# A change to a kernel

A Trainium2 kernel in raw Bass. Each change is traced through the code before it is run; then its result is given, and at the end why.

## The inputs

From the reference program:

~~~python
D_MODEL = 1024
BATCH = 1
SEQ = 512
DEPTH = 1
HEAD_DIM = 64
SB_HEADS = 8
SB_WIDTH = SB_HEADS * HEAD_DIM
RW_HEADS = 8
RW_WIDTH = RW_HEADS * HEAD_DIM
DECAY_LORA = 64
ICLR_LORA = 64
GATE_LORA = 160
N_BRANCHES = 2
SHIFT_WIDTH = 3 * RW_WIDTH + DECAY_LORA + ICLR_LORA + GATE_LORA
IN_COLS = 3 * SB_WIDTH + SHIFT_WIDTH + N_BRANCHES * D_MODEL
N_GROUPS = 4
EXPERTS_PER_GROUP = 8
N_EXPERTS = N_GROUPS * EXPERTS_PER_GROUP
TOP_K_IN_GROUP = 2
D_EXPERT = 512
Q_BLOCK = 128
NORM_EPS = 1e-6
GN_EPS = 64e-5
L2_EPS = 1e-12
kernel_name = 'hybrid_stickbreak_rwkv7_hmoe_block'
_drawn_inputs = setup_inputs
def setup_inputs(seed: int = 0) -> dict:
    key = jax.random.key(seed)
    ks = jax.random.split(key, 32)
    f32 = jnp.float32
    L = DEPTH
    def nrm(k, shape, scale):
        return jax.random.normal(k, shape, f32) * scale
    return {
        'x': nrm(ks[0], (BATCH, SEQ, D_MODEL), 1.0),
        'c': nrm(ks[1], (BATCH, D_MODEL), 1.0),
        'w_mod': nrm(ks[2], (L, D_MODEL, 6 * D_MODEL), 0.5 * D_MODEL ** -0.5),
        'b_mod': nrm(ks[3], (L, 6 * D_MODEL), 0.01),
        'norm_gains': 1.0 + nrm(ks[4], (L, 4, D_MODEL), 0.02),
        'w_in': nrm(ks[5], (L, D_MODEL, IN_COLS), D_MODEL ** -0.5),
        'gate_bias': nrm(ks[6], (L, N_BRANCHES * D_MODEL), 0.01),
        'shift_mu': jax.random.uniform(ks[7], (L, SHIFT_WIDTH), f32),
        'w0': nrm(ks[8], (L, RW_WIDTH), 0.5),
        'w_decay_up': nrm(ks[9], (L, DECAY_LORA, RW_WIDTH), 0.5 * DECAY_LORA ** -0.5),
        'a0': nrm(ks[10], (L, RW_WIDTH), 0.1),
        'w_iclr_up': nrm(ks[11], (L, ICLR_LORA, RW_WIDTH), ICLR_LORA ** -0.5),
        'w_gate_up': nrm(ks[12], (L, GATE_LORA, RW_WIDTH), GATE_LORA ** -0.5),
        'k_k': 0.85 + nrm(ks[13], (L, RW_WIDTH), 0.05),
        'k_a': 1.0 + nrm(ks[14], (L, RW_WIDTH), 0.05),
        'r_k': nrm(ks[15], (L, RW_HEADS, HEAD_DIM), 0.1),
        'lnx_w': 1.0 + nrm(ks[16], (L, RW_WIDTH), 0.02),
        'lnx_b': nrm(ks[17], (L, RW_WIDTH), 0.01),
        'w_o_sb': nrm(ks[18], (L, SB_WIDTH, D_MODEL), SB_WIDTH ** -0.5),
        'w_o_rw': nrm(ks[19], (L, RW_WIDTH, D_MODEL), RW_WIDTH ** -0.5),
        'w_out': nrm(ks[20], (L, D_MODEL, D_MODEL), D_MODEL ** -0.5),
        'w_group': nrm(ks[21], (L, D_MODEL, N_GROUPS), D_MODEL ** -0.5),
        'w_router': nrm(ks[22], (L, D_MODEL, N_EXPERTS), D_MODEL ** -0.5),
        'w_up1': nrm(ks[23], (L, N_EXPERTS, D_MODEL, D_EXPERT), D_MODEL ** -0.5),
        'w_up3': nrm(ks[24], (L, N_EXPERTS, D_MODEL, D_EXPERT), D_MODEL ** -0.5),
        'w_down': nrm(ks[25], (L, N_EXPERTS, D_EXPERT, D_MODEL), D_EXPERT ** -0.5),
    }
def setup_inputs(seed=0):
    import zlib
    import numpy as np
    out = dict(_drawn_inputs(seed))
    spreads = {}
    factors = {'gate_bias': 7.372, 'k_k': 4.407, 'lnx_w': 3.122, 'lnx_b': 8.0}
    for name, (base, spread) in spreads.items():
        noise = np.random.default_rng([zlib.crc32(name.encode()), seed]).standard_normal(out[name].shape)
        drawn = base * np.exp(spread * noise) if base else spread * noise
        out[name] = __import__('jax').numpy.asarray(drawn.astype(out[name].dtype))
    for name, factor in factors.items():
        out[name] = (out[name] * factor).astype(out[name].dtype)
    return out
~~~

## The kernel

This version passes the check below. Parts that the changes do not touch are left out, as marked.

~~~python
from contextlib import ExitStack
import numpy as np
import concourse.bass as bass
from concourse import mybir
F32 = mybir.dt.float32
F32R = mybir.dt.float32r
I32 = mybir.dt.int32
ALU = mybir.AluOpType
ACT = mybir.ActivationFunctionType
AX = mybir.AxisListType.X
P = 128
T = 512
# ... lines 13 to 16 left out
FT = W // P
HD = 64
NH = 8
C = 64
NCH = T // C
# ... lines 22 to 41 left out
_widths = [("ident", 128), ("ones", 128), ("eps", 4), ("ntri", 128), ("nones", 128), ("blk", 128), ("before", 128),
           ("strictU", 64), ("inclU", 64), ("eye", 64), ("lvlL", 6 * 64), ("lvlU", 6 * 64),
# ... lines 44 to 62 left out
def constants():
# ... lines 64 to 79 left out
    put("eye", r == c)
# ... lines 81 to 83 left out
    put("lvlU", np.concatenate([level(k, c, r) for k in range(6)], 1))
# ... lines 85 to 91 left out
def build(nc, x, c, w_mod, b_mod, gains, w_in, gate_bias, shift_mu, w0, w_decay_up, a0, w_iclr_up, w_gate_up,
# ... lines 93 to 95 left out
    with ctx:
# ... lines 97 to 149 left out
        idx_i = sb("idx_i", [P, MAXB], I32)
        idx_now = sb("idx_now", [P, NSET], I32)
        nblk_i = sb("nblk_i", [1, 24], I32)
        ps = ctx.enter_context(nc.psum_tensor("ps", [P, 8, 512], F32))
        psf = ps[:, :, :].rearrange("p b n -> p (b n)")
        def K(name):
            a, w = CONST[name]
            return cst[:, a:a + w]
# ... lines 158 to 160 left out
        def S(i, n=1):
# ... lines 162 to 164 left out
        eps_rms, eps_gn, one, nowhere = (K("eps")[:, i:i + 1] for i in range(4))
# ... lines 166 to 172 left out
        s_MT, s_X, s_XT, s_Mak, s_Mrb, s_Mrk, s_W = 10, 11, 12, 14, 3, 7, 6
# ... lines 174 to 180 left out
        chk = {i: arena[:, i, :].rearrange("p (f c t) -> p f c t", f=FT, c=NCH)
               for i in (s_MT, s_X, s_XT, s_Mak, s_Mrb, s_Mrk, s_W, s_B, s_Kd)}
# ... lines 183 to 278 left out
        gram_done, gram_evac, invw_done, invw_evac, invx_done, invx_evac, invt_done, invt_evac = (sem(n) for n in (
            "gram_done", "gram_evac", "invw_done", "invw_evac", "invx_done", "invx_evac", "invt_done", "invt_evac"))
# ... lines 281 to 342 left out
        before = {}
# ... lines 344 to 614 left out
        def _(act):
# ... lines 616 to 649 left out
            def weight_upper(n):
# ... lines 651 to 654 left out
                A(upper(n), chunk(name, KD)[:, ks, cols], ACT.Copy).then_inc(w_rounded, 1)
            weight_upper(0)
            weight_upper(1)
            for k in range(KD):
# ... lines 659 to 667 left out
                A(h_hi[:, k, :], h_first[:, k, :], ACT.Copy).then_inc(h_rounded, 1)
# ... lines 669 to 677 left out
            for n in range(N_RW):
                if n >= 2:
                    act.wait_ge(shifted, n - 1)
                evac(raw[0:32 if n == 2 else P, n % 2, 1:T + 1], ACT.Copy)
# ... lines 682 to 691 left out
            for f in range(FT):
                evac(S4(s_g)[:, f, :], ACT.Copy)
            act.wait_ge(cum_ready, 1)
            A(S(s_P), S(s_cum), ACT.Exp, scale=-DECAY)
            A(S(s_Pi), S(s_cum), ACT.Exp, scale=DECAY)
            A(S(s_sig), S(s_sig), ACT.Exp, scale=-DECAY).then_inc(exps_ready, 1)
            weight_upper(N_RW + 3)
            act.wait_ge(kk_max, FT)
            link(A(S(s_kk2), S(s_kk2), ACT.Ln))
            A(S(s_kk2), S(s_kk2), ACT.Exp, scale=-0.5).then_inc(rn_ready, 1)
            for f in range(FT):
                weight_upper(N_RW + 4 + f)
                evac(S4(s_q)[:, f, :], ACT.Copy, scale=HD ** -0.5)
            for f in range(FT):
                weight_upper(N_RW + 8 + f)
                evac(S4(s_ka)[:, f, :], ACT.Copy)
            act.wait_ge(tok_src, 1)
            for t in range(NT):
                evac(S4(s_va)[:, t, :], ACT.Copy)
            for n in range(0, 3 * NCH, 2):
                act.wait_ge(tr_done, n + 1)
                cc, dst = n % NCH, tok[(s_Vt, s_Bt, s_Kt)[n // NCH]]
                src = ps[0:64, n % 6, :].rearrange("p (f d) -> p f d", f=FT)
                A(dst[0:64, cc, :, :], src[:, :, 0:64], ACT.Copy)
                A(dst[64:128, cc, :, :], src[:, :, 64:128], ACT.Copy).then_inc(tr_act, 1)
            act.wait_ge(lora_in, 16 * 5)
            A(tri_r[:, 0, :], K("ntri"), ACT.Copy)
            A(tri_r[:, 1, :], K("nones"), ACT.Copy).then_inc(lora_tri, 1)
            nc.scalar.preload_act_table_set("natural_log_exp_and_others")
            def log_term(h):
                i = h % 2
                act.wait_ge(z_done, h // 2 + 1)
                if h >= 2:
                    act.wait_ge(cum_done, h - 1)
                link(A(l_buf[i], z_of[i], ACT.Abs))
                link(A(l_buf[i], l_buf[i], ACT.Exp, scale=-1.0))
                A(l_buf[i], l_buf[i], ACT.Ln, bias=one).then_inc(log_ready, 1)
            def round_term(h):
                act.wait_ge(sp_masked, h + 1)
                A(sp_hi[h % 2], e_buf[h % 2], ACT.Copy).then_inc(sp_rounded, 1)
            def weights_out(h):
                act.wait_ge(cum_done, h + 1)
                A(e_buf[h % 2], z_of[h % 2], ACT.Exp).then_inc(att_ready, 1)
            def gate_out(n):
                act.wait_ge(mix_done, n + 1)
                kept = merged[:, n, :] if n < 6 else gates_last[:, n - 6, :]
                A(kept, ps[:, 7 - n % 2, :], ACT.Identity, bias=V("gb", n)).then_inc(gs_evac, 1)
            def values_out(p):
                act.wait_ge(av_all, 2 * p + 2)
                A(S4(s_q)[:, p, :], ps[:, 6, :], ACT.Copy).then_inc(ysb_ready, 1)
            for p in range(NH // 2):
                log_term(2 * p)
                log_term(2 * p + 1)
                if p >= 1:
                    values_out(p - 1)
                round_term(2 * p)
                gate_out(2 * p)
                round_term(2 * p + 1)
                weights_out(2 * p)
                weights_out(2 * p + 1)
                gate_out(2 * p + 1)
            values_out(NH // 2 - 1)
            eyeb = K("eye").rearrange("p (o t) -> p o t", o=1).broadcast_to((P, FT * NCH, C))
            for place in (s_X, s_W):
                A(S(place).rearrange("p (g t) -> p g t", t=C), eyeb, ACT.Copy).then_inc(eye_copied, 1)
            act.wait_ge(gs_evac, KD)
            A(merged[:, 0:6, :], merged[:, 0:6, :], ACT.Sigmoid).then_inc(gs_ready, 1)
            act.wait_ge(dve_chunk, 8)
            A(h_kept[:, :, :], h_lo_last[:, :, :].bitcast(F32), ACT.Copy).then_inc(h_rounded, 1)
            act.wait_ge(h_rounded, KD + 1)
            A(merged[:, 6:KD, :], gates_last[:, :, :], ACT.Sigmoid).then_inc(gs_ready, 1)
            def by_parity(a):
                return a.rearrange("p (c h) t -> p h c t", h=2)
# ... lines 765 to 775 stand in the diff
                A(turned(s_XT, HD), turned(s_W, 0), ACT.Copy)
                A(turned(s_XT, 0), turned(s_W, HD), ACT.Copy).then_inc(invt_swap, 1)
            def output_evac(n):
                act.wait_ge(mix_done, KD + n + 1)
                if n >= 2:
                    act.wait_ge(sb_gated, n - 1)
                A(osb[:, n % 2, :], ps[:, 2 + n % 2, :], ACT.Copy).then_inc(osb_evac, 1)
            swap_halves(0)
            swap_halves(1)
            output_evac(0)
            swap_halves(2)
            output_evac(1)
            swap_halves(3)
# ... lines 789 to 794 stand in the diff
                n = i // 2
                hi, lo, whole_ = gate_half(i)
                if i % 4 == 0:
                    arrived(act, f"GR{n // 2}")
                if i % 2 == 0 and n >= 2:
                    act.wait_ge(mix_done, 2 * KD + n - 1)
                A(hi, whole_, ACT.Copy).then_inc(w_rounded, 1)
            gate_upper(0)
            gate_upper(1)
            for b in range(4):
                act.wait_ge(hp_done, 2 * (b // 2) + 2)
                for f0 in range(2):
                    first = 4 * (b // 2) + (b + f0) % 2
                    A(tok[s_H][:, first:first + 3:2, f0::2, :],
                      ps[:, HP_BANK[b], :].rearrange("p (c f d) -> p c f d", c=2, f=FT)[:, :, f0::2, :],
                      ACT.Copy).then_inc(hp_evac, 1)
            act.wait_ge(modc_turned, 1)
            A(shift_row, ps[:, 3, P:P + NG + E], ACT.Copy)
            link(A(prow[0:32, :], ps[0:32, 3, 0:P], ACT.Copy))
            act.dma_start(mod_dram.rearrange("m (f p) -> (m f) p", p=P), prow[0:32, :]).then_inc(rows_moved, 16)
            gate_upper(2)
            gate_upper(3)
            def gate_evac(n):
                act.wait_ge(mix_done, 2 * KD + (n + 1 if n < 6 else KD))
                A(gates_rw[:, n, :], ps[:, 2 + n % 2, :], ACT.Sigmoid, bias=V("gb", KD + n)).then_inc(gr_evac, 1)
            for cc in range(NCH):
                act.wait_ge(sa_done, cc + 1)
                if cc >= 2:
                    act.wait_ge(yc_done, cc - 1)
                A(SAs[:, cc % 2, :].rearrange("p (g b v) -> p g b v", b=2, v=HD),
                  ps[:, 4:6, 256:384].rearrange("p b (g v) -> p g b v", v=HD), ACT.Copy).then_inc(sa_evac, 1)
                act.wait_ge(yc_done, cc + 1)
                for a in (0, HD):
                    A(S4(s_y)[a:a + HD, :, C * cc:C * cc + C],
                      ps[HD - a:2 * HD - a, 7 if cc % 2 else 0, 0:256].rearrange("p (f t) -> p f t", f=FT),
                      ACT.Copy).then_inc(yc_evac, 1)
                for n in range(6):
                    if (KD * n + KD - 1) // GR_PART == cc:
                        gate_evac(n)
                        gate_upper(2 * n + 4)
                        gate_upper(2 * n + 5)
            act.dma_start(x1[:, :, :], x.rearrange("o (t p) n -> p (o t) n", p=P)).then_inc(x_in, 16)
            nc.scalar.preload_act_table_set("natural_log_exp_and_others")
            for f in range(FT):
                act.wait_ge(yrw_mean, f + 1)
                A(S4(s_y2)[:, f, :], S4(s_y)[:, f, :], ACT.Square).then_inc(gn_sq, 1)
            for f in range(FT):
                act.wait_ge(gn_sqsum, f + 1)
                norm = ps[:, GN_BANK[4 + f], :]
                link(A(norm, norm, ACT.Ln, scale=1.0 / HD, bias=eps_gn))
                A(norm, norm, ACT.Exp, scale=-0.5).then_inc(gn_rstd, 1)
            for f in range(FT):
                act.wait_ge(yrw_ready, f + 1)
                A(y_hi[f], S4(s_y)[:, f, :], ACT.Copy).then_inc(h_rounded, 1)
            gate_evac(6)
            gate_evac(7)
            nc.scalar.preload_act_table_set("natural_log_exp_and_others")
            def output_weight_upper(half, k):
                A(wo_hi[half][k], chunk(("WO1", "WO0")[half], KD)[:, k, :], ACT.Copy).then_inc(w_rounded, 1)
            arrived(act, "WO1")
            for k in range(KD):
                output_weight_upper(0, k)
                act.wait_ge(merged_ready, k + 1)
                A(m_hi[k], merged[:, k, :], ACT.Copy).then_inc(h_rounded, 1)
            arrived(act, "WO0")
            for k in range(KD):
                if k == 4:
                    act.wait_ge(mix_done, 4 * KD)
                output_weight_upper(1, k)
            for t in range(NT):
                act.wait_ge(y_done, t + 1)
                link(A(squares[:, 0:512], ps[:, t, :], ACT.Square, accum_out=V("ss", t)))
                A(V("ss", t), V("ss", t), ACT.Identity, scale=1.0 / D, bias=eps_rms).then_inc(half_squared, 1)
            for t in range(NT):
# ... lines 869 to 874 left out
                if t == NT - 1:
                    act.wait_ge(x1T_done, NT + 1)
                    A(x1T[:, t % 2, 0:4, :], ps[:, 2, :].rearrange("p (k t) -> p k t", k=4), ACT.Copy).then_inc(x1T_evac, 1)
# ... lines 878 to 880 left out
                if t < NT - 1:
                    act.wait_ge(x1T_done, t + 1)
                    A(x1T[:, t % 2, :, :], psf[:, 1024 * (t % 2):1024 * (t % 2) + D].rearrange("p (k t) -> p k t", k=KD),
                      ACT.Copy).then_inc(x1T_evac, 1)
# ... lines 885 to 887 left out
                link(A(halves_of(h2tok[:, t % 2, :]), by_halves(x1[:, t, :]), ACT.Copy, scale=V("rs", 8 + t)))
# ... lines 889 to 894 left out
            A(hrow[0], ps[:, 0, :], ACT.Copy).then_inc(rows_moved, 1)
# ... lines 896 to 901 left out
            def expert_act(blocks, weight, loaded=None, final=False):
# ... lines 903 to 909 left out
                for a, h in ((0, 0), (HD, 512)):
                    last = A(yo[a:a + HD, h:h + 512], ps[a:a + HD, DOWN_BANK, :], ACT.Copy, scale=weight[a:a + HD, :])
# ... lines 912 to 924 left out
            for t in range(NT):
                if t < 2:
                    A(row_order(x1_rows[t]), in_row_order(x1_stored[t]), ACT.Copy, scale=std2[:, t:t + 1]).then_inc(x1_ready, 1)
# ... lines 928 to 934 left out
        def _(dve):
# ... lines 936 to 1024 left out
            for f in range(FT):
                dve.wait_ge(pa_evac, 15 + f + 1)
                for cc in range(NCH):
                    sl = slice(C * cc, C * cc + C)
                    ins = nc.vector.tensor_tensor_scan(S4(s_cum)[:, f, sl], K("ones")[:, 0:C], S4(s_sig)[:, f, sl], 0.0,
# ... lines 1030 to 1043 left out
            ARv = S(s_AR, 2).rearrange("p (g a t) -> p g a t", a=2, t=C)
            P3 = lambda i: S(i).rearrange("p (g t) -> p g t", t=C)
# ... lines 1046 to 1058 left out
            link(CP(PC[:, :], P3(s_P)[:, :, C - 1]))
            link(TT(S(s_Kd), S(s_k), S(s_Pi), ALU.mult))
            pcb = PC[:, :].rearrange("p (g o) -> p g o", o=1).broadcast_to((P, FT * NCH, C))
# ... lines 1062 to 1074 left out
                CP(dst[0:64, cc, :, :], src[:, :, 0:64])
                CP(dst[64:128, cc, :, :], src[:, :, 64:128]).then_inc(tr_dve, 1)
            def gate_split_early(n):
                up, low, whole_ = gate_parts_early(n)
                arrived(dve, f"GS{n}")
                link(CP(up, whole_))
                TT(low, whole_, up.bitcast(F32), ALU.subtract).then_inc(w_split, 1)
            dve.wait_ge(tr_done, 3 * NCH)
            gate_split_early(0)
            for p in range(NH // 2):
                gate_split_early(2 * p + 1)
                if p >= 1:
                    dve.wait_ge(av_all, 2 * p)
                for i in range(2):
                    dve.wait_ge(log_ready, 2 * p + i + 1)
                    STT(e_buf[i], z_of[i], 0.0, l_buf[i], ALU.max, ALU.add).then_inc(sp_ready, 1)
                for i in range(2):
                    dve.wait_ge(sp_rounded, 2 * p + i + 1)
                    TT(sp_lo[i], e_buf[i], sp_hi[i].bitcast(F32), ALU.subtract).then_inc(sp_split, 1)
                if p < NH // 2 - 1:
                    gate_split_early(2 * p + 2)
                late_chunk(NH // 2 + p)
            modc = V("modc", 0, 32)
            own = eb[:, 0:2048].rearrange("p (j q n) -> p j q n", j=4, q=4)
            dve.wait_ge(av_all, NH)
            for j in range(NH):
                dve.wait_ge(lcol_done, j + 1)
                TT(own[:, j % 4], ps[:, LATE_BANK[j], :].rearrange("p (q n) -> p q n", q=4),
                   K("ident").rearrange("p (o n) -> p o n", o=1).broadcast_to((P, 4, P)), ALU.mult).then_inc(lcol_evac, 1)
                dve.wait_ge(lcol_evac, j + 1)
                ins = nc.vector.tensor_reduce(modc[:, 4 * j:4 * j + 4].rearrange("p (q o) -> p q o", o=1), own[:, j % 4], AX, ALU.add)
            dve.wait_ge(av_all, NH)
            eyeb = K("eye").rearrange("p (o t) -> p o t", o=1).broadcast_to((P, FT * NCH, C))
            link(CP(P3(s_XT), eyeb))
            dve.wait_ge(eye_copied, 2)
            def mk(name, k=0):
                return K(name)[:, 64 * k:64 * k + 64].rearrange("p (o t) -> p o t", o=1).broadcast_to((P, NCH, C))
            def late_columns():
                link(TT(modc, modc, V("bl", 0, 32), ALU.add))
                for m, (plus, gi) in enumerate(((0.0, 0), (0.0, None), (1.0, 1), (0.0, 2))):
                    if gi is not None:
                        ins = STT(V("modc", 8 * m, 8), V("modc", 8 * m, 8), plus, V("gl", 8 * gi, 8), ALU.add, ALU.mult)
                link(ins)
                by_col = lambda m: V("modc", 8 * m, 8).rearrange("p (k o) -> p k o", o=1).broadcast_to((P, KD, NG + E))
                dve.wait_ge(wr_in, 32)
                TT(shift_wr, wr[:, :, :], by_col(1), ALU.mult)
                TT(wr[:, :, :], wr[:, :, :], by_col(2), ALU.mult).then_inc(modc_ready, 1)
            for f in range(FT):
                BA = psf[:, 0:1024].rearrange("p (c a t) -> p c a t", c=NCH, a=2)
                KA = psf[:, 3072:4096].rearrange("p (c a t) -> p c a t", c=NCH, a=2)
                MM = ps[:, 4 + f % 2, :].rearrange("p (c t) -> p c t", c=NCH)
                dve.wait_ge(gram_done, 3 * f + 1)
                TT(chk[s_MT][:, f], BA[:, :, 0, :], mk("strictU"), ALU.mult)
                nc.vector.copy_predicated(chk[s_XT][:, f, f % 2::2], mk("lvlU")[:, 0:NCH // 2].bitcast(I32), BA[:, f % 2::2, 0, :])
                nc.vector.copy_predicated(chk[s_W][:, f, 1 - f % 2::2], mk("lvlU")[:, 0:NCH // 2].bitcast(I32),
                                          BA[:, 1 - f % 2::2, 0, :])
                dve.wait_ge(gram_done, 3 * f + 2)
                TT(chk[s_Mrb][:, f], BA[:, :, 1, :], mk("inclU"), ALU.mult).then_inc(gram_evac, 1)
                nc.vector.copy_predicated(chk[s_X][:, f], mk("lvlL").bitcast(I32), MM).then_inc(gram_evac, 1)
                dve.wait_ge(gram_done, 3 * f + 3)
                if f == 2:
                    dve.wait_ge(gs_ready, 2)
                TT(chk[s_Mak][:, f], KA[:, :, 0, :], mk("strictU"), ALU.mult)
                TT(chk[s_Mrk][:, f], KA[:, :, 1, :], mk("inclU"), ALU.mult).then_inc(gram_evac, 1)
                if f == FT - 1:
                    late_columns()
            def mk4(name, k):
                return K(name)[:, 64 * k:64 * k + 64].rearrange("p (o u t) -> p o u t", o=1, u=1).broadcast_to((P, 2, NCH // 2, C))
            for n in range(5 * FT):
                k, f = n // FT + 1, n % FT
                if k < 5:
                    dve.wait_ge(invx_done, n + 1)
# ... lines 1147 to 1155 stand in the diff
                TT(lo, whole_, hi.bitcast(F32), ALU.subtract).then_inc(w_split, 1)
            PCv = PC[:, :].rearrange("p (f c) -> p f c", c=NCH)
            f4 = lambda a: a.rearrange("p (f v) -> p f v", f=FT)
            pairs = lambda a: a.rearrange("p (g b v) -> p g b v", b=2, v=HD)
            for cc in range(NCH):
                if cc == 0:
                    dve.wait_ge(hp_evac, 8)
                    CP(Zs[:, :], tok[s_H][:, 0, :, :].rearrange("p f v -> p (f v)")).then_inc(zc_evac, 1)
                else:
                    dve.wait_ge(zc_done, cc)
                    dve.wait_ge(sa_done, cc)
                    TT(pairs(Zs), ps[:, 4:6, 0:128].rearrange("p b (g v) -> p g b v", v=HD),
                       tok[s_H][:, cc, :, :].rearrange("p (g b) v -> p g b v", b=2), ALU.add).then_inc(zc_evac, 1)
                if cc < NCH - 1:
                    if cc == 0:
                        dve.wait_ge(st_done, 1)
                        CP(ST[:, 1, :], ps[:, 6, 0:256]).then_inc(st_evac, 1)
                    else:
                        dve.wait_ge(st_evac, cc)
                        pc1 = PCv[:, :, cc:cc + 1].broadcast_to((P, FT, HD))
                        link(TT(f4(SD[:, :]), f4(ST[:, cc % 2, :]), pc1, ALU.mult))
                        dve.wait_ge(st_done, cc + 1)
                        dve.wait_ge(yc_done, cc)
                        TT(ST[:, (cc + 1) % 2, :], SD[:, :], ps[:, 6, 0:256], ALU.add).then_inc(st_evac, 1)
            for f in range(FT):
                dve.wait_ge(gn_sum, f + 1)
                STT(S4(s_y)[:, f, :], ps[:, GN_BANK[f], :], -1.0 / HD, S4(s_y)[:, f, :], ALU.mult, ALU.add).then_inc(yrw_mean, 1)
            for f in range(FT):
                dve.wait_ge(gn_rstd, f + 1)
                y, yn = S4(s_y)[:, f, :], ps[:, GN_BANK[4 + f], :]
                link(TT(yn, y, yn, ALU.mult))
                link(STT(yn, yn, V("lnw", f), S4(s_bonus)[:, f, :], ALU.mult, ALU.add))
                STT(y, yn, V("lnb", f), S4(s_g)[:, f, :], ALU.add, ALU.mult).then_inc(yrw_ready, 1)
            for f in range(FT):
                dve.wait_ge(h_rounded, KD + 1 + f + 1)
                TT(y_lo[:, f, :], S4(s_y)[:, f, :], y_hi[f].bitcast(F32), ALU.subtract).then_inc(h_split[1], 1)
            def merged_lower(k):
                dve.wait_ge(h_rounded, H_ROUNDED + k + 1)
                TT(m_lo[k], merged[:, k, :], m_hi[k].bitcast(F32), ALU.subtract).then_inc(h_split[1], 1)
            dve.wait_ge(sb_gated, KD)
            for n in range(KD):
                dve.wait_ge(gr_evac, max(n + 1, 6))
                dve.wait_ge(mix_done, 3 * KD + n + 1)
                link(TT(gated[:, n % 2, :], gates_rw[:, n, :], ps[:, n % 4, :], ALU.mult))
                TT(merged[:, n, :], merged[:, n, :], gated[:, n % 2, :], ALU.add).then_inc(merged_ready, 1)
                if n:
                    merged_lower(n - 1)
            merged_lower(KD - 1)
            dve.wait_ge(rows_moved, 80)
            dve.wait_ge(x_in, 32)
            for t in range(NT):
                dve.wait_ge(half_squared, t + 1)
                TT(y_late[:, t, :], ps[:, t, :], rows[:, 0, 512:1024], ALU.mult)
            logits = rsc[:, 0:NT * (NG + E)].rearrange("p (t n) -> p t n", t=NT)
            gl, el = logits[:, :, 0:NG], logits[:, :, NG:NG + E]
            bc = lambda a, n: a.broadcast_to((P, a.shape[1], n))
            ident3 = K("ident").rearrange("p (o q) -> p o q", o=1)
            io = K("iota64").rearrange("p (o n) -> p o n", o=1)
            o1 = lambda a: a.rearrange("p (t o) -> p t o", o=1)
            R = rview
            ohg, tmg = R(144, 16, 4), R(160, 16, 4)
            gmax, i_g, m1, m2, i1, i2 = (o1(rt[:, a:a + 4]) for a in (40, 44, 48, 52, 56, 60))
            ml, tme, oh1, oh2, oh = (R(a, 128, 4) for a in (176, 304, 432, 560, 688))
            def logits_out(t):
                dve.wait_ge(logit_done, t + 1)
                return STT(logits[:, t, :], ps[:, 4 + t, 0:NG + E], V("rs", 8 + t), shift_row, ALU.mult, ALU.add)
            def choose(t0):
                t1 = t0 + 2
                of = lambda a: a[:, t0:t1]
                def first_max(vals, n, mx, oh_, tmp, idx):
                    link(TT(of(tmp), of(vals), bc(of(mx), n), ALU.is_lt))
                    link(STT(of(tmp), of(tmp), 64.0, io[:, :, 0:n].broadcast_to((P, 2, n)), ALU.mult, ALU.add))
                    link(nc.vector.tensor_reduce(of(idx), of(tmp), AX, ALU.min))
# ... lines 1229 to 1279 left out
            link(TT(cmp7, cnt.rearrange("p (o e) -> p o e", o=1).broadcast_to((P, 7, E)),
                    K("m64")[:, 1:8].rearrange("p (m o) -> p m o", o=1).broadcast_to((P, 7, E)), ALU.is_gt))
            link(nc.vector.tensor_reduce(nov.rearrange("p (e o) -> p e o", o=1), cmp7.rearrange("p m e -> p e m"), AX, ALU.add))
            link(nc.vector.tensor_tensor_scan(ends, K("ones")[:, 0:E], nov, float(LOOPED), ALU.mult, ALU.add))
# ... lines 1284 to 1295 left out
            link(TT(c7, o1(rk_).broadcast_to((P, N2, 7)),
                    K("m64")[:, 1:8].rearrange("p (o m) -> p o m", o=1).broadcast_to((P, N2, 7)), ALU.is_ge))
# ... lines 1298 to 1308 left out
            for i in range(N2):
                TS(ohb[:, i, :], K("iota64")[:, 0:MAXB], blk_[:, i:i + 1], K("dest")[:, i:i + 1], ALU.is_equal, ALU.mult).then_inc(factor_ready, 1)
# ... lines 1311 to 1321 left out
            def blocks_over():
                ov = ovb
                b18 = K("blk18")[0:1, :].rearrange("p (m o) -> p m o", o=1).broadcast_to((1, MAXO, E))
# ... lines 1325 to 1330 left out
                link(TT(lt6, K("blk18")[0:1, 0:MAXO:NSET], ends[0:1, E - 1:E].broadcast_to((1, MAXO // NSET)), ALU.is_lt))
# ... lines 1332 to 1341 left out
            CP(slot_key, K("slot")[:, 0:NSET]).then_inc(back_step, 1)
# ... lines 1343 to 1395 left out
            for i in range(N2):
                TS(ohw[:, i, :], K("iota64")[:, 0:MAXB], blk_[:, i:i + 1], routf[:, i:i + 1], ALU.is_equal, ALU.mult).then_inc(factor_ready, 1)
# ... lines 1398 to 1404 left out
            def back_rows_last(u):
                b, slot = back[:, u, :], K("slot")[:, NSET + u:NSET + u + 1]
# ... lines 1407 to 1435 left out
        def _(pe):
            mm, tr = nc.tensor.matmul, nc.tensor.transpose
            ident = K("ident")
# ... lines 1439 to 1448 left out
            def mod_columns(i):
                pe.wait_ge(acc_ready, i + 1)
                row, half = EARLY[i] // 2, EARLY[i] % 2
                for k in range(4 * half, 4 * half + 4):
                    last = mm(ps[:, 7, KD * row + k:KD * row + k + 1], acc_e[:, row, P * k:P * k + P], K("ones")[:, 0:1],
                              start=True, stop=True, skip_group_check=True)
# ... lines 1455 to 1525 left out
            for f in range(FT):
# ... lines 1527 to 1530 left out
                mm(ps[:, 6 + f % 2, :], K("blk"), S4(s_kk2)[:, f, :], start=True, stop=True).then_inc(pd_done, 1)
            for n in range(N_RW + 1, len(proj_tiles)):
                project(n)
            def bonus_sums():
                pe.wait_ge(bonus_in, 1)
                for f in range(FT):
                    if f >= 2:
                        pe.wait_ge(bonus_ready, f - 1)
                    mm(ps[:, 6 + f % 2, :], K("blk"), S4(s_bonus)[:, f, :], start=True, stop=True).then_inc(pd_done, 1)
# ... lines 1540 to 1558 left out
            for n in range(3 * NCH):
# ... lines 1560 to 1564 left out
                for f in range(FT):
                    last = tr(ps[0:64, n % 6, P * f:P * f + P], S4(src)[:, f, C * cc:C * cc + C], ident)
# ... lines 1567 to 1569 left out
            def scores(p):
                if p >= 1:
                    pe.wait_ge(att_ready, 2 * p)
                for j in (0, 1, 3, 2):
                    for a in (0, HD):
                        o = (1536 if a else 0) + OFF[j]
                        last = mm(psf[:, o:o + WID[j]], S4(s_ka)[a:a + HD, p, P * j:P * j + P],
                                  S4(s_q)[a:a + HD, p, P * j:T], start=(j != 3), stop=True, skip_group_check=True)
                last.then_inc(z_done, 1)
            def sums(h):
                pe.wait_ge(sp_split, h + 1)
                for j in range(NT):
                    for jj in range(j, NT):
                        o = 1536 * (h % 2) + OFF[j] + P * (jj - j)
                        for sp in (sp_hi[h % 2], sp_lo[h % 2]):
                            last = mm(psf[:, o:o + WID[jj]], tri_r[:, 0 if jj == j else 1, :],
                                      sp[:, OFF[jj]:OFF[jj] + WID[jj]], start=False, stop=True, skip_group_check=True)
                last.then_inc(cum_done, 1)
            def values(p):
                pe.wait_ge(gs_evac, 2 * p + 2)
                pe.wait_ge(att_masked, 2 * p + 2)
                for j in range(NT):
                    for a in (0, HD):
                        h = 2 * p + a // HD
                        last = mm(ps[a:a + HD, 6, P * j:T], S4(s_va)[:, j, HD * h:HD * h + HD],
                                  e_buf[h % 2][:, OFF[j]:OFF[j] + WID[j]], start=(j == 0), stop=(j == NT - 1),
                                  skip_group_check=True)
# ... lines 1597 to 1640 left out
            for p in range(NH // 2):
                scores(p)
                if p >= 1:
                    values(p - 1)
                gate("GS", 2 * p, range(KD), 7)
                ahead = FILL_ATT + (2 if p == 0 else 0)
                gate("GS", 2 * p + 1, range(ahead), 6)
                if p == 0:
                    pe.wait_ge(lora_tri, 2)
                sums(2 * p)
                sums(2 * p + 1)
                gate("GS", 2 * p + 1, range(ahead, KD), 6)
            values(NH // 2 - 1)
            pe.wait_ge(lacc_ready, NH)
            def late_sum(j):
                if j >= 4:
                    earlier = max(i for i in range(j) if LATE_BANK[i] == LATE_BANK[j])
                    pe.wait_ge(lcol_evac, earlier + 1)
                mm(ps[:, LATE_BANK[j], :], K("ones"), acc_l[j], start=True, stop=True).then_inc(lcol_done, 1)
            for j in range(6):
                late_sum(j)
            pe.wait_ge(ysb_ready, FT)
            for f in range(FT):
                def products(src, o):
                    for cc in range(NCH):
                        for a in (0, HD):
                            last = mm(psf[a:a + HD, o + P * cc:o + P * cc + P], chk[src][a:a + HD, f, cc, :],
                                      AR[a:a + HD, f, cc, :, :].rearrange("p a t -> p (a t)"), start=True, stop=True,
                                      skip_group_check=True)
                    last.then_inc(gram_done, 1)
                if f >= 1:
                    if f == 1:
                        pe.wait_ge(lcol_evac, NH)
                    if f in GRAM_FILL:
                        attention_output(GRAM_FILL.index(f), range(FT))
                    pe.wait_ge(gram_evac, 3 * f - 1)
                products(s_B, 0)
                if f == 0:
                    late_sum(6)
                    late_sum(7)
                for cc in range(NCH):
                    for a in (0, HD):
                        last = mm(ps[a:a + HD, 4 + f % 2, C * cc:C * cc + C], AR[a:a + HD, f, cc, 0, :],
                                  chk[s_B][a:a + HD, f, cc, :], start=True, stop=True, skip_group_check=True)
                last.then_inc(gram_done, 1)
                if f >= 1:
                    pe.wait_ge(gram_evac, 3 * f)
                products(s_Kd, 3072)
            pe.wait_ge(gram_evac, 3 * FT)
            for n in range(len(GRAM_FILL), 3):
                attention_output(n, range(FT))
            def other_half(f, cc, a):
                return a if (f + cc) % 2 == 0 else HD - a
            def w_product(n):
                k, f = n // FT + 1, n % FT
                if k > 1:
                    pe.wait_ge(invx_evac, n - FT + 1)
                if n >= 1:
                    pe.wait_ge(invw_evac, n)
                for cc in range(NCH):
                    for a in (0, HD):
                        o = other_half(f, cc, a)
                        last = mm(ps[o:o + HD, cc % 2, C * (cc // 2):C * (cc // 2) + C], chk[s_MT][a:a + HD, f, cc, :],
                                  chk[s_X][a:a + HD, f, cc, :], start=True, stop=True, skip_group_check=True)
                last.then_inc(invw_done, 1)
            def x_product(n):
                f = n % FT
                if n >= 1:
                    pe.wait_ge(invx_evac, n)
                for cc in range(NCH):
                    for a in (0, HD):
                        i = other_half(f, cc, a)
# ... lines 1713 to 1725 stand in the diff
                if n < 5 * FT:
                    w_product(n)
                    attention_output(n // FT + 3, (n % FT,))
                if n >= 1:
                    pe.wait_ge(invw_evac, n)
                    pe.wait_ge(invt_swap, FT)
                    if n - 1 >= FT:
# ... lines 1733 to 1739 stand in the diff
            tr(ps[0:32, 3, 0:P], V("modc", 0, 32), ident)
            for k in range(KD):
                last = mm(ps[:, 3, P:P + NG + E], K("ones"), shift_wr[:, k, :], start=(k == 0), stop=(k == KD - 1),
                          skip_group_check=True)
            last.then_inc(modc_turned, 1)
            for cc in range(NCH):
                at = 256 * (cc % 4 // 2)
                for f in range(FT):
                    bank = HP_BANK[2 * (cc // 4) + (f + cc) % 2]
                    for a in (0, HD):
                        q = other_half(f, cc, a)
                        last = mm(ps[q:q + HD, bank, at + HD * f:at + HD * f + HD], chk[s_Mak][a:a + HD, f, cc, :],
                                  tok[s_Vt][a:a + HD, cc, f, :], start=True, stop=True, skip_group_check=True)
                if cc % 4 == 3:
                    last.then_inc(hp_done, 2)
            fa = [(f, a) for f2 in range(0, FT, 2) for a in (0, HD) for f in (f2, f2 + 1)]
            for cc in range(NCH):
                cur = ST[:, cc % 2, :]
                def gate_part(at):
                    n, k = divmod(GR_PART * cc + at, KD)
                    gate("GR", n, (k, k + 1), 2 + n % 2)
                gate_part(0)
                if cc:
                    pe.wait_ge(st_evac, cc)
                    for f, a in fa:
                        o = other_half(f, cc, a)
                        last = mm(ps[o:o + HD, 4 + f % 2, HD * (f // 2):HD * (f // 2) + HD], AR[a:a + HD, f, cc, 0, :],
                                  cur[a:a + HD, HD * f:HD * f + HD], start=True, stop=True, skip_group_check=True)
                    last.then_inc(zc_done, 1)
                gate_part(2)
                pe.wait_ge(zc_evac, cc + 1)
                for f, a in fa:
                    i = other_half(f, cc, a)
                    last = mm(ps[a:a + HD, 4 + f % 2, 256 + HD * (f // 2):256 + HD * (f // 2) + HD], chk[s_XT][i:i + HD, f, cc, :],
                              Zs[i:i + HD, HD * f:HD * f + HD], start=True, stop=True, skip_group_check=True)
                last.then_inc(sa_done, 1)
                gate_part(4)
                pe.wait_ge(sa_evac, cc + 1)
                sa = SAs[:, cc % 2, :]
                yb = 7 if cc % 2 else 0
                if cc >= 2:
                    pe.wait_ge(yc_evac, 2 * cc - 2)
                if cc == 0:
                    pe.wait_ge(hp_evac, 8)
                for f in range(FT):
                    for step in range(3):
                        for a in (0, HD):
                            if step < 2 and cc < NCH - 1:
                                turn, rows_, cols = (tok[s_Bt], sa, slice(HD * f, HD * f + HD)) if step == 0 else (
                                    tok[s_Kt], tok[s_Vt][:, cc, f, :], slice(0, HD))
                                last = mm(ps[a:a + HD, 6, HD * f:HD * f + HD], turn[a:a + HD, cc, f, :], rows_[a:a + HD, cols],
                                          start=(step == 0), stop=(step == 1), skip_group_check=True)
                                if (f, step, a) == (FT - 1, 1, HD):
                                    last.then_inc(st_done, 1)
                            if step > 0 or cc:
                                turn, moved = ((cur[:, HD * f:HD * f + HD], AR[:, f, cc, 1, :]),
                                               (sa[:, HD * f:HD * f + HD], chk[s_Mrb][:, f, cc, :]),
                                               (tok[s_Vt][:, cc, f, :], chk[s_Mrk][:, f, cc, :]))[step]
                                last = mm(ps[HD - a:2 * HD - a, yb, HD * f:HD * f + HD], turn[a:a + HD], moved[a:a + HD],
                                          start=(step == (0 if cc else 1)), stop=(step == 2), skip_group_check=True)
                last.then_inc(yc_done, 1)
            pe.wait_ge(yc_evac, 2 * NCH)
            for f in range(FT):
                mm(ps[:, GN_BANK[f], :], K("blk"), S4(s_y)[:, f, :], start=True, stop=True).then_inc(gn_sum, 1)
            pe.wait_ge(st_evac, NCH - 1)
            pe.wait_ge(zc_evac, NCH)
            for f in range(FT):
                pe.wait_ge(gn_sq, f + 1)
                pe.wait_ge(yrw_mean, f + 1)
                mm(ps[:, GN_BANK[4 + f], :], K("blk"), S4(s_y2)[:, f, :], start=True, stop=True).then_inc(gn_sqsum, 1)
                gate("GR", 6, (f,), 2)
            gate("GR", 6, range(4, KD), 2)
# ... lines 1812 to 1835 left out
            def router_logits(t):
                pe.wait_ge(x1T_evac, t + 1 if t < NT - 1 else NT + 1)
                for k in range(KD):
                    last = mm(ps[:, 4 + t, 0:NG + E], x1T[:, t % 2, k, :], wr[:, k, :], start=(k == 0),
                              stop=(k == KD - 1), skip_group_check=True)
# ... lines 1841 to 1862 left out
            def idle_products(count):
                for _ in range(count):
                    mm(ps[:, 1, :], K("ones"), cst[:, 0:512], start=True, stop=True, skip_group_check=True)
# ... lines 1866 to 1871 left out
            def ranks(t0):
                pe.wait_ge(oh_ready, t0 // 2 + 1)
                mm(ps[:, 4, E * t0:E * (t0 + 2)], K("before"), oh[:, t0:t0 + 2, :], start=(t0 == 0), stop=False, skip_group_check=True)
                for q in (t0, t0 + 1):
                    last = mm(ps[:, 4, E * (q + 1):E * (NT + 1)].rearrange("p (t e) -> p t e", e=E), K("ones"),
                              oh[:, q:q + 1, :].broadcast_to((P, NT - q, E)), start=False, stop=(q == NT - 1), skip_group_check=True)
# ... lines 1878 to 1897 left out
            def turn_rows(u, count):
                pe.wait_ge(hrow_in[u], count * 16)
                pe.sem_inc(register_pass, 1)
                turned(u)
            def turned(u):
                hv = hrow[u].rearrange("p (q k) -> p k q", k=KD // 2)
                for k in range(KD // 2):
                    last = tr(ps[:, 0, P * k:P * k + P], hv[:, k, :], ident)
                last.then_inc(hg_done, 1)
# ... lines 1907 to 1963 left out
            def key_products():
                for c in range(2):
                    pe.wait_ge(factor_ready, 2 * NT + 2 + c + 1)
                    last = mm(ps[:, BACK_BANK[1] + c, :], K("ones"), key_diag[:, c].rearrange("p t q -> p (t q)"), start=True, stop=True)
                last.then_inc(table_done, 1)
            pe.wait_ge(rows_moved, 16 * 5 + 1)
            turned(0)
# ... lines 1971 to 2024 left out
~~~

## The check

Each version is built for the chip and then run in the instruction-level simulator with its race detector on. The run must end, and the outputs must be finite and agree with the reference within bounds. A version can fail by a data race, a semaphore race, a deadlock, NaN or inf, wrong values, a read of memory that it has not written, or a refusal by the build. The simulator fills memory that was never written with NaN and refuses most reads of bytes that still belong to an earlier tile.

## Change 1, to the kernel above

~~~diff
--- before.py
+++ after.py
@@ -765,11 +765,15 @@
             def w_out_of_psum(n):
                 act.wait_ge(invw_done, n + 1)
                 if n >= FT:
-                    act.wait_ge(invt_done, n - FT + 1)
+                    act.wait_ge(invx_done, n - FT + 1)
                 else:
                     act.wait_ge(invt_swap, n + 1)
                 A(by_parity(chk[s_W][:, n % FT]), ps[:, 0:2, 0:256].rearrange("p h (c t) -> p h c t", t=C),
                   ACT.Copy).then_inc(invw_evac, 1)
+            def turned_out_of_psum(n):
+                act.wait_ge(invt_done, n + 1)
+                A(by_parity(chk[s_XT][:, n % FT]), ps[:, 6:8, 0:256].rearrange("p h (c t) -> p h c t", t=C),
+                  ACT.Copy).then_inc(invt_evac, 1)
             def swap_halves(f):
                 act.wait_ge(gram_evac, 3 * f + 1)
                 turned = lambda i, a: by_parity(chk[i][a:a + HD, f])[:, 1 - f % 2]
@@ -789,6 +793,8 @@
             output_evac(2)
             for n in range(5 * FT):
                 w_out_of_psum(n)
+                if 0 <= n - 2 < 4 * FT:
+                    turned_out_of_psum(n - 2)
                 if n % FT == FT - 1:
                     output_evac(n // FT + 3)
             def gate_upper(i):
@@ -1147,9 +1153,10 @@
                     X_new = ps[:, 4:6, 0:256].rearrange("p h (c t) -> p h c t", t=C)
                     nc.vector.copy_predicated(chk[s_X][:, f].rearrange("p (c h) t -> p h c t", h=2), mk4("lvlL", k).bitcast(I32),
                                               X_new).then_inc(invx_evac, 1)
-                dve.wait_ge(invt_done, n + 1)
-                nc.vector.copy_predicated(chk[s_XT][:, f], mk("lvlU", k).bitcast(I32),
-                                          ps[:, 6 + n % 2, :].rearrange("p (c t) -> p c t", c=NCH)).then_inc(invt_evac, 1)
+                else:
+                    dve.wait_ge(invt_done, n + 1)
+                    nc.vector.copy_predicated(chk[s_XT][:, f], mk("lvlU", k).bitcast(I32),
+                                              ps[:, 4 + n % 2, :].rearrange("p (c t) -> p c t", c=NCH)).then_inc(invt_evac, 1)
             for i in range(2):
                 hi, lo, whole_ = gate_half(i)
                 dve.wait_ge(w_rounded, N_UNITS + i + 1)
@@ -1713,13 +1720,23 @@
                         last = mm(ps[a:a + HD, 4 + cc % 2, C * (cc // 2):C * (cc // 2) + C], chk[s_XT][i:i + HD, f, cc, :],
                                   chk[s_W][i:i + HD, f, cc, :], start=True, stop=True, skip_group_check=True)
                 last.then_inc(invx_done, 1)
+            def turned(n):
+                f = n % FT
+                pe.wait_ge(invx_evac, n + 1)
+                if n >= 1:
+                    pe.wait_ge(invt_evac, n)
+                for cc in range(NCH):
+                    for a in (0, HD):
+                        o = other_half(f, cc, a)
+                        last = mm(ps[o:o + HD, 6 + cc % 2, C * (cc // 2):C * (cc // 2) + C], chk[s_X][a:a + HD, f, cc, :],
+                                  K("eye")[a:a + HD, :], start=True, stop=True, skip_group_check=True)
+                last.then_inc(invt_done, 1)
             def xt_product(n):
                 f = n % FT
-                if n >= 2:
-                    pe.wait_ge(invt_evac, n - 1)
+                pe.wait_ge(*((invx_evac, 4 * FT) if n < 4 * FT + 2 else (invt_evac, n - 1)))
                 for cc in range(NCH):
                     for a in (0, HD):
-                        last = mm(ps[a:a + HD, 6 + n % 2, C * cc:C * cc + C], chk[s_W][a:a + HD, f, cc, :],
+                        last = mm(ps[a:a + HD, 4 + n % 2, C * cc:C * cc + C], chk[s_W][a:a + HD, f, cc, :],
                                   chk[s_XT][a:a + HD, f, cc, :], start=True, stop=True, skip_group_check=True)
                 last.then_inc(invt_done, 1)
             for n in range(5 * FT + 1):
@@ -1733,7 +1750,12 @@
                         pe.wait_ge(invt_evac, n - FT)
                     if n - 1 < 4 * FT:
                         x_product(n - 1)
-                    xt_product(n - 1)
+                        if n >= 2:
+                            turned(n - 2)
+                    else:
+                        if n - 2 < 4 * FT:
+                            turned(n - 2)
+                        xt_product(n - 1)
             pe.wait_ge(invt_evac, 5 * FT)
             pe.wait_ge(osb_evac, KD)
             pe.wait_ge(modc_ready, 1)
~~~

### Trace

1. Hunks in order.
   - ACT `w_out_of_psum`: for n >= FT it waits on `invx_done` instead of `invt_done`.
   - ACT new `turned_out_of_psum(n)`: copies banks 6:8, columns 0:256, into `chk[s_XT]` and increments `invt_evac`.
   - ACT loop: calls it with n - 2, for values 0..15, after `w_out_of_psum(n)`.
   - DVE loop: the XT evacuation runs only for n = 16..19, reads bank 4 + n%2 and increments `invt_evac`.
   - PE new `turned(n)`: X times `eye` into banks 6 and 7, increments `invt_done`. `xt_product` moves to banks 4/5 with a new wait.
   - PE loop: `turned(n - 2)` is inserted; `xt_product` runs only for 16..19.

2. Is the arithmetic the same? `turned` computes X.T @ eye. X at partitions a goes to o = `other_half(f, cc, a)`, and `x_product` reads XT at i = `other_half(f, cc, a)`, so the placement agrees. The matmul writes bank 6 + cc%2, column C*(cc//2). The copy views ps[:, 6:8, 0:256] as p h c t and the destination through `(c h) t -> h c t`, so cc = 2c + h on both sides, shape (128, 2, 4, 64). `eye` fills all 128 rows usefully: the passing code broadcasts `K("eye")` over both halves as the identity start of X and XT. X and XT get mirrored masks (`lvlL`, `lvlU`), so XT after level k is the transpose of X after level k. Level 5 still updates XT by the predicated copy, and the printed lines afterwards read only XT.

3. Operands and names. Stationary X and moving eye both start at partition a and are float32. ACT may read PSUM and write SBUF. The PE block defines `turned` again later as `turned(u)`; Python runs the inversion loop before that second `def`, so its calls get the first function, and `turn_rows` later gets the second. The ACT lambda `turned` is local to `swap_halves`.

4. W reuse. For n = 4, `w_out_of_psum` waits `invx_done` 1, so `x_product(0)` has read W[0]. `xt_product` no longer reads W before level 5. For n = 19 the wait is 16, which is the final count of `invx_done`. W written at n = 16 is read by `xt_product(16)` in PE trip 17 after `invw_evac` 17, and nothing in the loop overwrites it afterwards.

5. X and XT hazards. `turned(0)` waits `invx_evac` 1, so X[0] is new and `x_product(0)` has finished reading XT[0]. ACT writes XT[0] after `invt_done` 1. `x_product(4)` in trip 5 waits `invt_evac` 1. `xt_product(16)` in trip 17 waits 13, which covers the copy for n = 12. DVE overwrites X[0] after `invx_done` 5, issued by PE behind `turned(0)`; the Trainium skill says matmuls start and complete in program order. That closes both directions.

6. Banks. `turned(0)` enters banks 6/7 after PE saw `gram_evac` 12, covering KA. `turned(n)` waits `invt_evac` n, so the preceding copy has left. `xt_product(16)` and `(17)` enter banks 4 and 5 after `invx_evac` 16, the last X evacuation. `xt_product(18)` waits `invt_evac` 17 and `(19)` waits 18. Later users of these banks follow `pe.wait_ge(invt_evac, 5 * FT)` = 20 = 16 + 4. Each matmul has its own columns and single start/stop, so clearing the written bits loses nothing. In `turned` the two row halves of one cc land in opposite partition halves, and the next cc changes bank.

7. Deadlock? PE: w0; w1, x0; w2, x1, turned 0; w3, x2, turned 1; w4, x3, turned 2. ACT: w0, w1, w2, t0, w3, t1, output 3, w4, t2. PE w3 needs `invw_evac` 3, ACT's w2, which precedes t0. `turned(1)` needs t0, whose `invt_done` 1 came from trip 2. w4 needs ACT's w3 and `invx_evac` 1. Output 3 needs the fill finished in trip 3. Last trips: `turned(15)` in trip 17 needs `invx_evac` 16 and t14, which follows ACT's w16. `xt_product(19)` in trip 20 needs DVE's second predicated copy. No cycle appears.

8. `invt_evac` now has two incrementing engines. Can DVE's increment for n = 16 precede ACT's for t15? `xt_product(16)` knows only t14 (`turned(15)` waited 15) and w16, so yes: the sixteenth and seventeenth increments are mutually unordered.
   - Waits up to 15: `turned(15)` met 15 before any DVE increment could exist, so waits 13, 14 and 15 are unambiguous.
   - Wait 17, `xt_product(18)` in trip 19: could DVE's n = 16 and n = 17 stand in for t15? `w_product(19)` earlier in that trip waited `invw_evac` 19, ACT's w18, which stands behind t15 on ACT's strict FIFO queue. All 16 ACT increments are therefore in, and 17 requires DVE's first. Bank 4 is free.
   - Trip 20's wait for 16 is already met; 18 then needs DVE's second, and 20 needs everything.

   Every wait protects what it must. Whether the detector objects to two unordered increments below thresholds 16 and 17 is not shown by the printed lines.

9. After the loop, ACT has seen `invt_done` 16 through t15, the same value its old last wait gave before `gate_upper(0)`. DVE still waits `invt_done` 20 before going on. Where `gate_half` places its data is left out.

10. Weighing: the data paths, banks and counts close. The riskiest access is `xt_product(18)` writing bank 4 under the shared `invt_evac`; the `invw_evac` 19 wait in `w_product(19)` closes it. A semaphore race report is the remaining possibility; the forecast is a pass.

Verdict before the run: it passes the check (chance of passing: 66 in 100).

### Result

The version passed the check.

## Why change 1 passed

A near version failed with a data race:

~~~text
PsumBankConflict: PSUM bank conflict (core 0): Activation READ(ps) and the earlier PE WRITE(ps) both use PSUM bank 6, partitions 0-31, and nothing orders them: the earlier instruction is PE instruction #2310 and engine Activation is only synchronized with PE instructions through #2296.
Prior Instruction I-5639 :  PE Matmult out=[dt.float32@ps_set+3264:[[4096, 64], [1, 64]]] in=[dt.float32@cst_set+118340:[[1835, 64], [1, 64]], dt.float32@arena_set+2252672:[[34816, 64], [1, 64]]] start_tensor_calc=True stop_tensor_calc=True tile_size=(64, 64) tile_position=(64, 0) 
[cut]
~~~

From that version to this one:

~~~diff
--- before.py
+++ after.py
@@ -1751,8 +1751,10 @@
                     if n - 1 < 4 * FT:
                         x_product(n - 1)
+                        if n >= 2:
+                            turned(n - 2)
                     else:
+                        if n - 2 < 4 * FT:
+                            turned(n - 2)
                         xt_product(n - 1)
-                if 0 <= n - 2 < 4 * FT:
-                    turned(n - 2)
             pe.wait_ge(invt_evac, 5 * FT)
             pe.wait_ge(osb_evac, KD)
~~~

`turned(n)` and `xt_product(n)` both end in `last.then_inc(invt_done, 1)`, so a wait on `invt_done` only counts increments. It names the right product only if PE issues them in index order. The handover at trip 17 is the weak point. `turned_out_of_psum(15)` waits for 16, which must be `turned(15)`.

The loop keeps this right with `turned(n - 2)` placed before `xt_product(n - 1)` in the `else` branch. Fifteen increments come from `turned(0)` to `turned(14)`, and the sixteenth from `turned(15)`. `xt_product(16)` gives the seventeenth, which DVE's wait for 17 expects.

The near version called `turned(n - 2)` after `xt_product(n - 1)`. There `xt_product(16)` supplied the sixteenth increment, and ACT could read banks 6 and 7 while `turned(15)` wrote them.

The message fits. The moving operand is `cst`, and 3264 = 6 * 512 + 192 is bank 6 with `cc // 2` = 3, so `cc` = 6. Row 64 going to column 0 needs odd `f`; `turned(15)` has `f` = 3. Each product is 16 matmuls, and PE #2310 is 14 past #2296: likely the fourteenth matmul of `turned(15)`, just after `xt_product(16)`.

The counting rule follows from the code and the unordered pair from the message. The Trainium skill adds that matmuls complete in program order and that two engines must be kept apart by bank × quadrant.

On a chip. No chip run of this version is shown, and a pass in the simulator leaves that open.

The trace in hindsight. The reasons reach the outcome but miss the nearest risk. Steps 5, 7 and 9 use `invt_done` values 1 and 16, yet none asks which product makes the sixteenth increment. Step 8 asks that question of `invt_evac` alone, and step 10 names `xt_product(18)` on bank 4 as riskiest; the near version broke on bank 6 through `invt_done`.



Step 8's recount holds: in trip 19, `invw_evac` 19 puts `turned_out_of_psum(15)` before the wait for 17. Its open doubt is settled for the simulator: the detector accepted ACT and DVE increments of `invt_evac` that are unordered below those thresholds.

Step 7's claim that the fill for output 3 ends in trip 3 rests on `attention_output`, whose body is left out.

To carry over. When two producers increment one semaphore and a pipelined loop hands over from one to the other, list the increments in issue order at the handover trip and check that each awaited count belongs to the product its reader takes.
